# A change to a kernel

A Trainium2 kernel in Tile. Each change is traced through the code before it is run; then its result is given, and at the end why.

## The inputs

From the reference program:

~~~python
D_MODEL = 1024
BATCH = 1
SEQ = 2048
DEPTH = 1
CHUNK = 64
QBLOCK = 128
HEAD_DIM = 64
MIX_WIDTH = D_MODEL
A_HEADS = 4
A_WIDTH = A_HEADS * 2 * HEAD_DIM
B_HEADS = 8
B_WIDTH = B_HEADS * HEAD_DIM
IN_WIDTH = 6 * 512
D_FF = ((8 * D_MODEL // 3 + 255) // 256) * 256
PLE_DIM = 256
ROPE_THETA = 10000.0
LN_EPS = 1e-5
DEEPNORM_ALPHA = (2.0 * DEPTH) ** 0.25
DEEPNORM_BETA = (8.0 * DEPTH) ** -0.25
kernel_name = "hymba_diff_stickbreak_deepnorm_encoder"
_first_inputs = setup_inputs
_narrow_inputs = setup_inputs
~~~

The reference program's inputs, by name, type and shape:

~~~text
x: float32 [1, 2048, 1024]
p: float32 [1, 1, 2048, 256]
ln_emb_g: float32 [1024]
ln_emb_b: float32 [1024]
w_in: float32 [1, 1024, 3072]
lam_q1: float32 [1, 64]
lam_k1: float32 [1, 64]
lam_q2: float32 [1, 64]
lam_k2: float32 [1, 64]
subln_g: float32 [1, 128]
w_out: float32 [1, 1024, 1024]
ln1_g: float32 [1, 1024]
ln1_b: float32 [1, 1024]
w_ffn_gate: float32 [1, 1024, 2816]
w_ffn_up: float32 [1, 1024, 2816]
w_ffn_down: float32 [1, 2816, 1024]
ln2_g: float32 [1, 1024]
ln2_b: float32 [1, 1024]
w_ple_gate: float32 [1, 1024, 1024]
b_ple_gate: float32 [1, 1024]
w_ple_proj: float32 [1, 256, 1024]
ln3_g: float32 [1, 1024]
ln3_b: float32 [1, 1024]
~~~

## The kernel

This version passes the check below. Parts that the changes do not touch are left out, as marked.

~~~python
import math
from contextlib import ExitStack
import numpy as np
import concourse.bass as bass
import concourse.tile as tile
from concourse import mybir
from concourse.masks import make_identity
F32 = mybir.dt.float32
F32R = mybir.dt.float32r
BF16 = mybir.dt.bfloat16
AF = mybir.ActivationFunctionType
ALU = mybir.AluOpType
AX = mybir.AxisListType
PSUM = bass.MemoryType.PSUM
DRAM = bass.MemoryType.DRAM
S = 2048
D = 1024
KT = D // 128
FF = 2816
NF = FF // 128
PLE = 256
TG = 512
NTG = S // TG
EPS = 1e-5
ALPHA = 2.0 ** 0.25
NEG = -1e30
# ... lines 27 to 33 stand in the diff
        self.sizes = dict((id(p), n) for p, n in pools)
        self.i = 0
    def tile(self, shape, dtype, name, tag):
        p = self.slots[self.i % len(self.slots)]
        self.i += 1
        return p.tile(shape, dtype, name=name, tag=tag, bufs=self.sizes[id(p)])
class Order:
    def __init__(self, tc):
        self.tc = tc
    def after(self, later, earlier):
        self.tc.add_manual_dep(later, earlier, mybir.DependencyInfo(
            mybir.DependencyClass.NoSync, mybir.DependencyReason.DATA), reason="Order")
    def traced(self, since):
        res = []
# ... lines 48 to 55 left out
class Pace(Order):
    def __init__(self, tc, share, slack):
        super().__init__(tc)
        self.share, self.slack = share, slack
        self.marks, self.end = [], 0.0
        self.at, self.n = 0.0, 0
    def lead(self, g):
        for c in g:
            self.end += c
            self.marks.append((self.end, self.last()))
    def fill(self, g):
        last = self.last()
        for c in g:
            pos = self.share * (self.at - self.slack)
            new = self.traced(last)
            last = new[0].name if new else last
            while self.n < len(self.marks) - 1 and self.marks[self.n + 1][0] <= pos:
                self.n += 1
            if pos > 0:
                for i in new:
                    self.after(i, self.marks[self.n][1])
            self.at += c
class Tables(Order):
# ... lines 79 to 92 stand in the diff
    nc = tc.nc
    vec, act, pe, pool, sync = nc.vector, nc.scalar, nc.tensor, nc.gpsimd, nc.sync
    def f(t):
        return t.bitcast(F32)
    def pools(es, side="left"):
        return lambda n, bufs, **kw: es.enter_context(
            tc.tile_pool(name=n, bufs=bufs, reuse_waits="tile", side=side, **kw))
    const = ctx.enter_context(tc.tile_pool(name="const", bufs=1))
    dram = ctx.enter_context(tc.tile_pool(name="scratch", bufs=1, space=DRAM))
    h0_d = dram.tile([S, D], F32, name="h0_d")
    qA_d = dram.tile([8, 2, 64, S], F32, name="qA_d")
    kA_d = dram.tile([8, 2, 64, S], F32, name="kA_d")
    qB_d = dram.tile([8, 2, 64, S], F32, name="qB_d")
    kB_d = dram.tile([8, 2, 64, S], F32, name="kB_d")
# ... lines 107 to 112 stand in the diff
    vec.tensor_copy(identb, ident)
    maskA = const.tile([128, 64], BF16, name="maskA")
# ... lines 115 to 126 left out
    scrap = const.tile([128, 1], F32, name="scrap")
    neglam = const.tile([128, 1], F32, name="neglam")
    gs2 = const.tile([128, 1], F32, name="gs2")
    with tc.tile_pool(name="lamp", bufs=1) as lp:
# ... lines 131 to 134 left out
        vec.tensor_tensor(out=pr, in0=lam[:, 0:4:2], in1=lam[:, 1:4:2], op=ALU.mult)
        sm = lp.tile([128, 2], F32, name="sm")
        vec.tensor_reduce(out=sm, in_=pr, axis=AX.X, op=ALU.add)
        ee = lp.tile([128, 2], F32, name="ee")
        act.activation(out=ee, in_=sm, func=AF.Exp)
        vec.tensor_tensor(out=neglam, in0=ee[:, 1:2], in1=ee[:, 0:1], op=ALU.subtract)
        vec.tensor_scalar(out=neglam, in0=neglam, scalar1=-LAM_INIT, scalar2=None, op0=ALU.add)
        gcol = lp.tile([128, 1], F32, name="gcol")
        sync.dma_start(out=gcol, in_=a["subln_g"])
        vec.tensor_scalar(out=gs2, in0=gcol, scalar1=(1.0 - LAM_INIT) * RS, scalar2=None, op0=ALU.mult)
    pl = pools(ctx)
    rp, wpa, hp0 = pl("raw", 3), pl("wa", 5), pl("hT", 8)
    acc, gu, att, avp = (pl(n, b, space=PSUM) for n, b in (("acc", 2), ("gu", 2), ("att", 3), ("avp", 1)))
    four = Ring((acc, 2), (gu, 2))
    tables = Tables(tc, scrap, epst)
    def bank(p, shape, name):
        return p.tile(shape, F32, name=name, tag="bank")
    def mm3(ps, lh, ll, rh, rl, first, last):
        pe.matmul(ps, lh, rh, start=first, stop=False)
        pe.matmul(ps, lh, rl, start=False, stop=False)
        pe.matmul(ps, ll, rh, start=False, stop=last)
    def split(src, hi, lo, lo_eng=None, scale=None):
        if scale is None:
            act.activation(out=hi, in_=src, func=AF.Copy)
            (lo_eng or vec).tensor_tensor(out=lo, in0=src, in1=f(hi), op=ALU.subtract)
        else:
            act.activation(out=hi, in_=src, func=AF.Copy, scale=scale)
            (lo_eng or vec).scalar_tensor_tensor(out=lo, in0=src, scalar=scale, in1=f(hi),
                                                 op0=ALU.mult, op1=ALU.subtract)
    def load_gb(gp, *names):
        res = []
        for name in names:
            row = []
            for i in range(2):
                t = gp.tile([128, 512], F32, name="gb", tag="gb")
                sync.dma_start(out=t, in_=a[name][:, 512 * i:512 * i + 512].to_broadcast([128, 512]))
                row.append(t)
            res.append(row)
        return res
    hs = [slice(0, 512), slice(512, 1024)]
    def layer_norm(sp, src, dst, g, b):
        st = sp.tile([128, 2, 6], F32, name="st", tag="st")
        for j in range(2):
            vec.bn_stats(out=st[:, j], in_=src[:, hs[j]])
        mv = sp.tile([128, 2], F32, name="mv", tag="mv")
        vec.bn_aggr(out=mv, in_=st)
        rstd = sp.tile([128, 2], F32, name="rstd", tag="rstd")
        pool.tensor_tensor(out=rstd[:, 1:2], in0=mv[:, 1:2], in1=epst, op=ALU.add)
        pool.tensor_tensor(out=rstd[:, 0:1], in0=rstd[:, 1:2], in1=mhalf[:, 0:1], op=ALU.pow)
        for j in range(2):
            vec.scalar_tensor_tensor(out=src[:, hs[j]], in0=src[:, hs[j]], scalar=mv[:, 0:1], in1=g[j],
                                     op0=ALU.subtract, op1=ALU.mult)
# ... lines 187 to 194 stand in the diff
                pe.transpose(ps[:, 128 * j:128 * j + 128], src_tiles[j][:, 128 * k:128 * k + 128], ident)
# ... lines 196 to 202 stand in the diff
        sync.dma_start(out=raw, in_=src)
        w = wp.tile([128, 2] + n, F32R, name="w", tag=tag)
        split(raw, w[:, 0], w[:, 1], lo_eng=pool)
        return w
# ... lines 207 to 212 stand in the diff
            s = min(st, key=lambda s: s[3] + (1 - s[3]) * s[2] / s[1])
            try:
                cost = next(s[0])
                s[2] += cost
# ... lines 217 to 290 stand in the diff
        es_, ls = {}, {}
        for m in (1, 0):
            qt = kp.tile([128, 2, QG], F32R, name="qt", tag="qt", bufs=4)
            for r in range(2):
                sync.dma_start(out=f(qt[64 * r:64 * r + 64]),
# ... lines 296 to 303 stand in the diff
                sync.dma_start(out=f(kt), in_=kA_d[2 * h + m, :, :, k0:k0 + 512].rearrange("s d t -> (s d) t"))
# ... lines 305 to 311 stand in the diff
                    if diag:
                        pe.matmul(ps[:, w - 64:w], identb, maskA, start=False, stop=True)
                    e0 = k0 % 1024
                    vec.tensor_scalar(out=es_[m, t][k0 // 1024][:, e0:e0 + w], in0=ps[:, :w], scalar1=-1.0,
                                      scalar2=mx[t][:, i - 1:i] if i else 3.0e38, op0=ALU.mult, op1=ALU.min,
                                      accum_out=mx[t][:, i:i + 1])
                    yield w * 2 / 2400
            for t in range(2):
# ... lines 320 to 326 stand in the diff
                    l = l[:, 2:3]
                ls[m, t] = l[:, 0:1]
        l0s = sp.tile([128, 2], F32, name="l0s", tag="l0s")
        for t in range(2):
            r = sp.tile([128, 1], F32, name="r", tag="r")
            vec.reciprocal(out=r, in_=ls[1, t])
            vec.scalar_tensor_tensor(out=r, in0=ls[0, t], scalar=neglam, in1=r, op0=ALU.mult, op1=ALU.mult)
            vec.tensor_scalar(out=l0s[:, t:t + 1], in0=ls[0, t], scalar1=RS, scalar2=None, op0=ALU.mult)
            for i, (e0, e1) in enumerate(zip(es_[0, t], es_[1, t])):
                ks = slice(0, min(nk[t] - 1024 * i, 1024))
# ... lines 337 to 349 stand in the diff
                    if i + u <= q0 // 128 + j:
                        k = i + u
                        pe.transpose(ps[:, u, 128 * j:128 * j + 128],
                                     ws[j][k // 8][:, 128 * (k % 8):128 * (k % 8) + 128], ident)
# ... lines 354 to 361 left out
        for i in range(0, last + 1, 2):
# ... lines 363 to 368 left out
            for u in range(2):
                c0 = 128 if i + u == last else 0
                mm3(av[:, c0:], vt[:, (i + u) % 4, 0], vt[:, (i + u) % 4, 1],
                    wt[:, 0, u, c0:], wt[:, 1, u, c0:], i + u == 0, i + u == last)
            yield 1.07 if i + 2 <= last else 0.64
        y = sp.tile([128, QG], F32, name="y", tag="y", bufs=2)
        act.activation(out=y, in_=av, func=AF.Copy)
# ... lines 376 to 383 stand in the diff
        vec.scalar_tensor_tensor(out=le, in0=l0s, scalar=EPS, in1=l0s, op0=ALU.mult, op1=ALU.mult)
        den = sp.tile([128, 2], F32, name="den", tag="den", bufs=2)
        vec.scalar_tensor_tensor(out=den, in0=ss, scalar=1.0 / 128.0, in1=le, op0=ALU.mult, op1=ALU.add)
# ... lines 387 to 402 stand in the diff
            if sub == 0 and u == 0:
                if c == tg:
                    qt = kp.tile([128, 2, TG], F32R, name="qt", tag="qt", bufs=2)
# ... lines 406 to 417 left out
            if u == 0:
                st[blk] = [], vt
# ... lines 420 to 426 stand in the diff
                pe.matmul(ps[:, w - 128:w], identb, maskB, start=False, stop=True)
            om = oms[rot[0] % len(oms)]
# ... lines 429 to 436 stand in the diff
            if c:
                vec.tensor_copy(out=cy[:, t:t + 1], in_=pr[:, 0:1])
            pool.tensor_tensor(out=be[:, :w], in0=be[:, :w], in1=pr[:, 1:w + 1], op=ALU.mult)
            st[blk][0].append(be)
            return w * 2 / 2400
# ... lines 442 to 448 stand in the diff
                for j in range(u if cut else 0, 2):
                    i = 2 * p + u
                    pe.transpose(pt[:, u, 128 * j:128 * j + 128], ws[j][:, 128 * i:128 * i + 128], ident)
            if cut:
                split(pt[:, 0], wt[:, 0, 0], wt[:, 1, 0])
# ... lines 454 to 457 left out
        def sums(blk, p, wt, cut):
            h, c, sub = blk
# ... lines 460 to 463 left out
            for u in range(2):
                i = 2 * p + u
                c0 = 128 if cut and u else 0
# ... lines 467 to 472 left out
        def finish(h):
# ... lines 474 to 478 left out
            r0 = 64 * (h % 2)
            sync.dma_start(out=mix_d[4 + h // 2, r0:r0 + 64, q0:q0 + TG], in_=mo)
        steps = [(blk, p) for blk in blocks for p in range(pairs(blk))]
        after = dict(zip(blocks, blocks[1:]))
# ... lines 483 to 487 left out
        for n, (blk, p) in enumerate(steps):
            first, last = p == 0, p == pairs(blk) - 1
# ... lines 490 to 500 left out
    def b_pools(es, name):
        pl = pools(es, "right")
        kp, ep, wp, sp, op, cp = (pl(name + n, b) for n, b in
                                  (("k", 2), ("e", 1), ("w", 2), ("s", 3), ("o", 1), ("c", 1)))
        oms = []
        for i in range(2):
# ... lines 507 to 577 stand in the diff
                    split(raw, t[:, 0], t[:, 1], lo_eng=pool)
                    ts.append(t)
                return lambda k, j, s: ts[k][:, s, 128 * j:128 * j + 128]
            def turn_rows(src, ts):
# ... lines 582 to 607 left out
            def done(g):
# ... lines 609 to 618 left out
            def load_h0(tg):
                ht = []
                for j in range(4):
                    t = tk.tile([128, D], F32, name="tok", tag="tok")
                    r0 = tg * TG + 128 * j
# ... lines 624 to 626 left out
            def out_proj(ht, x):
                for fh in range(2):
                    wide(x, "w_out", fh, lambda j, ps: add_to(ht[j][:, hs[fh]], ps, True))
            def normed(ht, name, then):
                g, b = load_gb(gp, name + "_g", name + "_b")
                for j in range(4):
                    layer_norm(sp, ht[j], ht[j], g, b)
# ... lines 634 to 641 stand in the diff
                    for kh in range(2):
                        raw = w1.tile([128, 4, 128], F32, name="w1r", tag="w1r", bufs=2)
                        sync.dma_start(out=raw, in_=a[name][m, :, 4 * kh:4 * kh + 4])
                        w = w1.tile([128, 2, 4, 128], F32R, name="w1", tag="w1")
                        split(raw, w[:, 0], w[:, 1], lo_eng=pool)
                        for k in range(4):
                            kk = 4 * kh + k
                            mm3(ps, w[:, 0, k], w[:, 1, k], hT[kk][:, 0], hT[kk][:, 1], kk == 0, kk == KT - 1)
# ... lines 650 to 673 stand in the diff
                    if m1 < NF:
                        for fh in range(2):
                            ws = [w_tile("w_ffn_down", m, fh) for m in range(m0, m1)]
                            for j in range(4):
                                yield from down(ws, fh, j)
                    else:
                        ws = [[w_tile("w_ffn_down", m, fh) for m in range(m0, m1)] for fh in range(2)]
                        for j in range(4):
                            for fh in range(2):
                                yield from down(ws[fh], fh, j)
            def load_p(tg, tp, tag):
                ts = []
                for k in range(2):
# ... lines 687 to 693 stand in the diff
                r0 = tg * TG + 128 * j
# ... lines 695 to 703 stand in the diff
                for fh in range(2):
                    gt = [fp.tile([128, 2, 512], F32, name="gt", tag="ft") for _ in range(2)]
                    gs = [gt[j // 2][:, j % 2] for j in range(4)]
                    wide(x, "w_ple_gate", fh, lambda j, ps: gate(gs[j], bg[fh], ps))
                    ws = [w_tile("w_ple_proj", k, fh) for k in range(2)]
# ... lines 709 to 711 left out
            def last(tg, h2, px, gx):
                h2T = []
                es_ = [tk.tile([128, D], F32, name="e", tag="tok") for _ in range(4)]
                for fh in range(2):
                    ws = [w_tile("w_ple_proj", k, fh) for k in range(2)]
# ... lines 717 to 720 left out
                ws = [[w_tile("w_ple_gate", k, fh) for k in range(KT)] for fh in range(2)]
                def gates(j):
                    gt = fp.tile([128, D], F32, name="gt", tag="ft")
                    for fh in range(2):
                        gate(gt[:, hs[fh]], bg[fh], done(summed(rows(h2T), ws[fh], j)))
                        gated(h2[j][:, hs[fh]], gt[:, hs[fh]], es_[j][:, hs[fh]])
                g, b = load_gb(gp, "ln3_g", "ln3_b")
                for j in range(4):
# ... lines 729 to 794 stand in the diff
def layout(inputs):
    i = {k: np.asarray(v) for k, v in inputs.items()}
    o = {"x": i["x"][0], "pT": i["p"][0, 0].T}
    for n in ("ln_emb_g", "ln_emb_b"):
        o[n] = i[n].reshape(1, D)
# ... lines 800 to 804 left out
    parts = []
# ... lines 806 to 813 left out
    o["cos"] = np.tile(np.cos(ang), (4, 1))
    o["sin"] = np.tile(np.sin(ang), (4, 1))
# ... lines 816 to 834 left out
~~~

## The check

Each version is built for the chip and then run in the instruction-level simulator with its race detector on. The run must end, and the outputs must be finite and agree with the reference within bounds. A version can fail by a data race, a semaphore race, a deadlock, NaN or inf, wrong values, a read of memory that it has not written, or a refusal by the build. The simulator fills memory that was never written with NaN and refuses most reads of bytes that still belong to an earlier tile. Tile gives a tile its slot at its first write; tiles of one tag take their slots in the order in which the code first writes them, while other ready work may be reordered; a deadlock over slots is found when the kernel is built. The race detector takes semaphore waits and drains, with what follows from them, as order. Queue order serves between TensorE's matmuls and transposes, except in the row-tile case below; on another engine it does not order a compute instruction's write after an earlier compute instruction's read, whatever the distance. It also counts as data races, when nothing orders them, two engines on one PSUM bank and 32-partition quadrant, reads included; two matmuls from different row tiles of one tiling mode into one bank and quadrant; and two Pool instructions in which different Q7 cores both read or both write the same 16 partitions, the cores being counted from each operand's start partition. A wait on an engine's compute instruction covers its earlier compute instructions. Most reads of SBUF or PSUM bytes last written under another tensor's name are refused, padding included.

## Change 1, to the kernel above

~~~diff
--- before.py
+++ after.py
@@ -27,7 +27,10 @@
 LAM_INIT = 0.8 - 0.6 * math.exp(-0.3 * 0)
 RS = 2.0 ** -11
 PE = mybir.EngineType.PE
-SH0, SL0, SWITCH, PA, PB = 0.5,60,[12,12],[(.4,10),(.6,10)],[(.3,6),(.5,6),(.3,6)]
+FIRST = ((0.8, 3.0), 4, (("b", 0, (0, 8)), ("a", 0, (0, 4)), ("a", 1, (0, 4))))
+LEADS = [((0.5, 3.0), (("b", 1, (0, 8)), ("a", 2, (0, 4)))),
+         ((0.5, 3.0), (("b", 2, (0, 8)), ("a", 3, (0, 2)))),
+         ((0.5, 3.0), (("a", 3, (2, 4)), ("b", 3, (0, 8))))]
 class Ring:
     def __init__(self, *pools):
         self.slots = [p for p, n in pools for _ in range(n)]
@@ -79,14 +82,15 @@
     def __init__(self, tc, scrap, src):
         super().__init__(tc)
         self.scrap, self.src = scrap, src
-        self.gate, self.ops = None, []
-    def switch(self, func):
-        g = self.tc.nc.scalar.activation(out=self.scrap, in_=self.src, func=func).ins
-        for i in self.ops:
-            self.after(g, i)
-        self.gate, self.ops = g.name, []
-    def run(self, **kw):
-        i = self.tc.nc.scalar.activation(**kw).ins
+        self.func, self.gate, self.ops = None, None, []
+    def run(self, func, **kw):
+        act = self.tc.nc.scalar
+        if func != self.func:
+            g = act.activation(out=self.scrap, in_=self.src, func=func).ins
+            for i in self.ops:
+                self.after(g, i)
+            self.func, self.gate, self.ops = func, g.name, []
+        i = act.activation(func=func, **kw).ins
         self.after(i, self.gate)
         self.ops.append(i.name)
 def trunk(tc, ctx, a, out):
@@ -107,6 +111,7 @@
     vA_d = dram.tile([S, 4, 2, 128], F32, name="vA_d")
     vB_d = dram.tile([S, 8, 2, 64], F32, name="vB_d")
     mix_d = dram.tile([KT, 128, S], F32, name="mix_d")
+    hT_d = dram.tile([NTG - 1, KT, 128, 2, TG], F32, name="hT_d")
     ident = const.tile([128, 128], F32, name="ident")
     make_identity(nc, ident)
     identb = const.tile([128, 128], BF16, name="identb")
@@ -187,8 +192,7 @@
         for j in range(2):
             vec.scalar_tensor_tensor(out=dst[:, hs[j]], in0=src[:, hs[j]], scalar=rstd[:, 0:1], in1=b[j],
                                      op0=ALU.mult, op1=ALU.add)
-    def to_T(hp, src_tiles):
-        res = []
+    def to_T(hp, src_tiles, res):
         for k in range(KT):
             ps = bank(att, [128, TG], "ps")
             for j in range(4):
@@ -196,7 +200,7 @@
             t = hp.tile([128, 2, TG], F32R, name="hT", tag="hT")
             split(ps, t[:, 0], t[:, 1])
             res.append(t)
-        return res
+            yield 0.44
     def load_w(wp, src, tag="w"):
         n = list(src.shape[1:])
         raw = rp.tile([128] + n, F32, name="raw", tag="raw")
@@ -207,6 +211,8 @@
     def drain(g):
         for _ in g:
             pass
+    def merge(*streams):
+        drain(merged(*streams))
     def merged(*streams):
         st = [[x[0], float(x[1]), 0.0, x[2] if len(x) > 2 else 0.0] for x in streams]
         while st:
@@ -217,74 +223,133 @@
                 yield cost
             except StopIteration:
                 st.remove(s)
-    def w_cols(wp, c, i):
-        c0 = 512 * c + 256 * i
-        ws = [load_w(wp, a["w_in"][256 * k:256 * k + 256, c0:c0 + 256].rearrange("(r p) c -> p r c", p=128))
+    def w_cols(wp, w0, n, tag="w"):
+        if n == 512:
+            return [load_w(wp, a["w_in"][128 * k:128 * k + 128, w0:w0 + n], tag) for k in range(KT)]
+        ws = [load_w(wp, a["w_in"][256 * k:256 * k + 256, w0:w0 + n].rearrange("(r p) c -> p r c", p=128), tag)
               for k in range(KT // 2)]
         return [w[:, :, r] for w in ws for r in range(2)]
-    def project(c, i, hT, tg, ws, op, cs):
+    def project(c, hT, tg, wp, op, pp, js=None, ws=None):
         c0 = tg * TG
-        def columns(m0):
-            ps = bank(four, [128, TG], "pj")
-            for k in range(KT):
-                mm3(ps, ws[k][:, 0, m0:m0 + 128], ws[k][:, 1, m0:m0 + 128], hT[k][:, 0], hT[k][:, 1],
-                    k == 0, k == KT - 1)
-                yield 0.65
-            return ps
         if c in (0, 1):
+            cs = op.tile([128, 2, TG], F32, name="cs", tag="cs", bufs=1)
+            sync.dma_start(out=cs[:, 0], in_=a["cos"][:, c0:c0 + TG])
+            sync.dma_start(out=cs[:, 1], in_=a["sin"][:, c0:c0 + TG])
             dst = qA_d if c == 0 else kA_d
-            ps = []
-            for hf in range(2):
-                ps.append((yield from columns(128 * hf)))
-            t = [op.tile([128, 2, TG], F32, name=f"rt{n}", tag="hl") for n in range(2)]
-            for n in range(2):
-                vec.tensor_tensor(out=t[n][:, 0], in0=ps[n], in1=cs[:, n], op=ALU.mult)
-                vec.tensor_tensor(out=t[1 - n][:, 1], in0=ps[n], in1=cs[:, 1 - n], op=ALU.mult)
-            pool.tensor_tensor(out=t[0][:, 0], in0=t[0][:, 0], in1=t[1][:, 0], op=ALU.subtract)
-            pool.tensor_tensor(out=t[0][:, 1], in0=t[0][:, 1], in1=t[1][:, 1], op=ALU.add)
-            for hf in range(2):
-                hl = op.tile([128, 2, TG], F32R, name="hl", tag="hl")
-                split(t[0][:, hf], hl[:, 0], hl[:, 1], scale=0.125 if c == 0 else None)
-                for s in range(2):
-                    sync.dma_start(out=dst[4 * i:4 * i + 4, s, 32 * hf:32 * hf + 32, c0:c0 + TG], in_=f(hl[:, s]))
-        elif c in (3, 4):
+            for j in js:
+                ws = ws or w_cols(wp, 512 * c + 256 * j, 256)
+                ps = []
+                for hf in range(2):
+                    p_ = bank(pp, [128, TG], "pj")
+                    m0 = 128 * hf
+                    for k in range(KT):
+                        mm3(p_, ws[k][:, 0, m0:m0 + 128], ws[k][:, 1, m0:m0 + 128],
+                            hT[k][:, 0], hT[k][:, 1], k == 0, k == KT - 1)
+                        yield 0.65
+                    ps.append(p_)
+                t = [op.tile([128, 2, TG], F32, name=f"rt{i}", tag="hl") for i in range(2)]
+                for i in range(2):
+                    vec.tensor_tensor(out=t[i][:, 0], in0=ps[i], in1=cs[:, i], op=ALU.mult)
+                    vec.tensor_tensor(out=t[1 - i][:, 1], in0=ps[i], in1=cs[:, 1 - i], op=ALU.mult)
+                pool.tensor_tensor(out=t[0][:, 0], in0=t[0][:, 0], in1=t[1][:, 0], op=ALU.subtract)
+                pool.tensor_tensor(out=t[0][:, 1], in0=t[0][:, 1], in1=t[1][:, 1], op=ALU.add)
+                for hf in range(2):
+                    hl = op.tile([128, 2, TG], F32R, name="hl", tag="hl")
+                    split(t[0][:, hf], hl[:, 0], hl[:, 1], scale=0.125 if c == 0 else None)
+                    for s in range(2):
+                        sync.dma_start(out=dst[4 * j:4 * j + 4, s, 32 * hf:32 * hf + 32, c0:c0 + TG],
+                                       in_=f(hl[:, s]))
+            return
+        if c in (3, 4):
             dst = qB_d if c == 3 else kB_d
-            for m in range(2):
-                ps = yield from columns(128 * m)
-                hl = op.tile([128, 2, TG], F32R, name="hl", tag="hl")
-                split(ps, hl[:, 0], hl[:, 1], scale=0.125 if c == 3 else None)
-                h = 4 * i + 2 * m
-                for s in range(2):
-                    sync.dma_start(out=dst[h:h + 2, s, :, c0:c0 + TG], in_=f(hl[:, s]))
-        else:
-            nh, hd, dst = (2, 128, vA_d) if c == 2 else (4, 64, vB_d)
+            for j in range(2):
+                ws = w_cols(wp, 512 * c + 256 * j, 256)
+                for m in range(2 * j, 2 * j + 2):
+                    p_ = bank(pp, [128, TG], "pj")
+                    m0 = 128 * (m % 2)
+                    for k in range(KT):
+                        mm3(p_, ws[k][:, 0, m0:m0 + 128], ws[k][:, 1, m0:m0 + 128],
+                            hT[k][:, 0], hT[k][:, 1], k == 0, k == KT - 1)
+                        yield 0.65
+                    hl = op.tile([128, 2, TG], F32R, name="hl", tag="hl")
+                    split(p_, hl[:, 0], hl[:, 1], scale=0.125 if c == 3 else None)
+                    for s in range(2):
+                        sync.dma_start(out=dst[2 * m:2 * m + 2, s, :, c0:c0 + TG], in_=f(hl[:, s]))
+            return
+        nh, hd, dst, n = (4, 128, vA_d, 512) if c == 2 else (4, 64, vB_d, 256)
+        for i in range(512 // n):
+            if n == 256:
+                ws = w_cols(wp, 512 * c + n * i, n)
             for j in range(4):
-                ps = bank(four, [128, 256], "pj")
+                p_ = bank(pp, [128, n], "pj")
                 t0 = 128 * j
                 for k in range(KT):
-                    mm3(ps, hT[k][:, 0, t0:t0 + 128], hT[k][:, 1, t0:t0 + 128], ws[k][:, 0], ws[k][:, 1],
-                        k == 0, k == KT - 1)
-                    yield 0.325
+                    mm3(p_, hT[k][:, 0, t0:t0 + 128], hT[k][:, 1, t0:t0 + 128],
+                        ws[k][:, 0], ws[k][:, 1], k == 0, k == KT - 1)
+                    yield 0.65 * n / 512
                 hl = op.tile([128, nh, 2, hd], F32R, name="hl", tag="hl")
-                split(ps.rearrange("p (h e) -> p h e", h=nh), hl[:, :, 0], hl[:, :, 1])
-                sync.dma_start(out=dst[c0 + t0:c0 + t0 + 128, nh * i:nh * i + nh], in_=f(hl))
+                split(p_.rearrange("p (h e) -> p h e", h=nh), hl[:, :, 0], hl[:, :, 1])
+                sync.dma_start(out=dst[c0 + t0:c0 + t0 + 128, 4 * i:4 * i + 4], in_=f(hl))
+    def stage_embed(hp, op):
+        with ExitStack() as es:
+            pl = pools(es, "right")
+            hx, xp, sp, gp, w1, w4 = (pl(n, b) for n, b in (("e_h", 4), ("e_x", 4), ("e_s", 4), ("e_g", 4),
+                                                            ("e_w", 8), ("e_w4", 4)))
+            hp = Ring((hp, 8), (hx, 4))
+            gb = []
+            def embed(tg):
+                tiles = []
+                for j in range(4):
+                    r0 = tg * TG + j * 128
+                    ht = xp.tile([128, D], F32, name="ht", tag="ht")
+                    sync.dma_start(out=ht, in_=a["x"][r0:r0 + 128])
+                    if not gb:
+                        gb.extend(load_gb(gp, "ln_emb_g", "ln_emb_b"))
+                    layer_norm(sp, ht, ht, *gb)
+                    sync.dma_start(out=h0_d[r0:r0 + 128], in_=ht)
+                    tiles.append(ht)
+                return tiles
+            wres = {}
+            def chunks(tg, hT, cs):
+                for c in cs:
+                    if c not in wres:
+                        wres[c] = w_cols(w1 if c == 2 else w4, 512 * c, 512 if c == 2 else 256, f"w{c}")
+                    yield from project(c, hT, tg, None, op, four, (0,), wres[c])
+            def turn(tg, tiles, hT):
+                yield from to_T(hp, tiles, hT)
+                for k in range(KT):
+                    if tg:
+                        sync.dma_start(out=hT_d[tg - 1, k], in_=f(hT[k]))
+            hT = []
+            drain(turn(NTG - 1, embed(NTG - 1), hT))
+            for tg in range(NTG - 1, -1, -1):
+                if tg:
+                    tiles = embed(tg - 1)
+                drain(chunks(tg, hT, (0, 1)))
+                nxt = []
+                if tg:
+                    merge((chunks(tg, hT, (2,)), 20.8), (turn(tg - 1, tiles, nxt), 3.5))
+                    hT = nxt
+                else:
+                    drain(chunks(tg, hT, (2,)))
+            return hT
     QG = 256
-    def group_a(tg, kp, ep, e1p, wp, sp):
+    def group_a(tg, heads, kp, ep, e1p, wp, sp, sc, tp):
         pend = tail = nt = None
-        for h in range(4):
+        for h in range(*heads):
             for qg in (2 * tg, 2 * tg + 1):
                 box = []
-                gens = [(scores_a(h, qg, box, kp, ep, e1p, sp), 4 * (qg * 2 + 1.5) * 128 * 2 / 2400 + 0.2)]
+                gens = [(scores_a(h, qg, box, kp, ep, e1p, sp, sc), 4 * (qg * 2 + 1.5) * 128 * 2 / 2400 + 0.2)]
                 if pend:
                     gens.append(pend)
                 if tail:
-                    gens.append((tail_a(*tail, sp), 1.0, 0.05))
+                    gens.append((tail_a(*tail, sp, tp), 1.0, 0.05))
                 yield from merged(*gens)
                 tail, nt = nt, []
-                pend = (sums_a(h, qg, box, nt, kp, wp, sp), (qg + 1) * 1.07, 0.25)
-        yield from merged(pend, (tail_a(*tail, sp), 1.0, 0.05))
-        yield from tail_a(*nt, sp)
-    def scores_a(h, qg, box, kp, ep, e1p, sp):
+                pend = (sums_a(h, qg, box, nt, kp, wp, sp, tp), (qg + 1) * 1.07, 0.25)
+        yield from merged(pend, (tail_a(*tail, sp, tp), 1.0, 0.05))
+        yield from tail_a(*nt, sp, tp)
+    def scores_a(h, qg, box, kp, ep, e1p, sp, sc):
         q0 = qg * QG
         nk = [q0 + 128, q0 + 256]
         parts = range(0, nk[1], 512)
@@ -296,8 +361,7 @@
                                in_=qA_d[2 * h + m, :, :, q0:q0 + QG].rearrange("s d t -> d s t"))
             mx = []
             for t in range(2):
-                es_[m, t] = [(e1p if m else ep).tile([128, 1024], F32, name="e", tag="hT" if m else "e",
-                                                     bufs=4) for _ in range(0, nk[t], 1024)]
+                es_[m, t] = [(e1p if m else ep)() for _ in range(0, nk[t], 1024)]
                 mx.append(sp.tile([128, 4], F32, name="mx", tag="mx"))
             for i, k0 in enumerate(parts):
                 kt = kp.tile([128, 512], F32R, name="kt", tag="kt", bufs=4)
@@ -305,7 +369,7 @@
                 for t in range(2):
                     w = min(512, nk[t] - k0)
                     diag = k0 + w == nk[t]
-                    ps = bank(att, [128, 512], "ps")
+                    ps = bank(sc, [128, 512], "ps")
                     ks, qs = kt[:, :w], slice(128 * t, 128 * t + 128)
                     pe.matmul(ps[:, :w], qt[:, 0, qs], ks, start=True, stop=False)
                     pe.matmul(ps[:, :w], qt[:, 1, qs], ks, start=False, stop=not diag)
@@ -320,7 +384,7 @@
                 l = sp.tile([128, 3], F32, name="l", tag="l")
                 for i, e in enumerate(es_[m, t]):
                     e = e[:, :min(nk[t] - 1024 * i, 1024)]
-                    tables.run(out=e, in_=e, func=AF.Exp, scale=-1.0, bias=mx[t][:, len(parts) - 1:len(parts)],
+                    tables.run(AF.Exp, out=e, in_=e, scale=-1.0, bias=mx[t][:, len(parts) - 1:len(parts)],
                                accum_out=l[:, i:i + 1])
                 if len(es_[m, t]) > 1:
                     vec.tensor_tensor(out=l[:, 2:3], in0=l[:, 0:1], in1=l[:, 1:2], op=ALU.add)
@@ -337,13 +401,13 @@
                 vec.tensor_scalar(out=e1[:, ks], in0=e1[:, ks], scalar1=r, scalar2=None, op0=ALU.mult)
                 pool.tensor_tensor(out=e0[:, ks], in0=e0[:, ks], in1=e1[:, ks], op=ALU.add)
         box.extend((es_[0, 0], es_[0, 1], l0s))
-    def sums_a(h, qg, box, tail, kp, wp, sp):
+    def sums_a(h, qg, box, tail, kp, wp, sp, tp):
         q0 = qg * QG
         ws, l0s = box[:2], box[2]
         av = bank(avp, [128, QG], "av")
         last = q0 // 128 + 1
         def turned(i):
-            ps = bank(att, [128, 2, QG], "pt")
+            ps = bank(tp, [128, 2, QG], "pt")
             wt = wp.tile([128, 2, 2, QG], F32R, name="wt", tag="wt", bufs=2)
             for u in range(2):
                 for j in range(2):
@@ -376,8 +440,8 @@
         sq = sp.tile([128, QG], F32, name="sq", tag="sq", bufs=1)
         act.activation(out=sq, in_=av, func=AF.Square, scale=RS)
         tail.extend((h, q0, y, sq, l0s))
-    def tail_a(h, q0, y, sq, l0s, sp):
-        ss = bank(att, [128, 2], "ss")
+    def tail_a(h, q0, y, sq, l0s, sp, tp):
+        ss = bank(tp, [128, 2], "ss")
         for t in range(2):
             pe.matmul(ss[:, t:t + 1], sq[:, 128 * t:128 * t + 128], ones, start=True, stop=True)
         le = sp.tile([128, 2], F32, name="le", tag="le", bufs=2)
@@ -387,16 +451,16 @@
         rst = sp.tile([128, 2], F32, name="rst", tag="rst", bufs=2)
         pool.tensor_tensor(out=rst, in0=den, in1=mhalf[:, 0:2], op=ALU.pow)
         yield 0.5
-        rb = bank(att, [128, QG], "rb")
+        rb = bank(tp, [128, QG], "rb")
         for t in range(2):
             pe.transpose(rb[:, 128 * t:128 * t + 128], rst[:, t:t + 1].to_broadcast([128, 128]), ident)
         vec.scalar_tensor_tensor(out=y, in0=y, scalar=gs2, in1=rb, op0=ALU.mult, op1=ALU.mult)
         sync.dma_start(out=mix_d[h, :, q0:q0 + QG], in_=y)
         yield 0.4
     rot = [0]
-    def group_b(tg, ep, oms, sp, kp, wp, op):
+    def group_b(tg, heads, ep, oms, sp, kp, wp, op, sc, tp):
         q0 = tg * TG
-        blocks = [(h, c, sub) for h in range(8) for c in range(tg, -1, -1) for sub in range(2)]
+        blocks = [(h, c, sub) for h in range(*heads) for c in range(tg, -1, -1) for sub in range(2)]
         st = {}
         def scores(blk, u):
             h, c, sub = blk
@@ -420,7 +484,7 @@
             t = 2 * sub + u
             diag = c == tg
             w = 128 * (t + 1) if diag else 512
-            ps = bank(att, [128, 512], "ps")
+            ps = bank(sc, [128, 512], "ps")
             pe.matmul(ps[:, :w], qt[:, 0, 128 * t:128 * t + 128], kt[:, :w], start=True, stop=False)
             pe.matmul(ps[:, :w], qt[:, 1, 128 * t:128 * t + 128], kt[:, :w], start=False, stop=not diag)
             if diag:
@@ -429,8 +493,8 @@
             rot[0] += 1
             be = ep.tile([128, 512], F32, name="be", tag="be", bufs=6)
             pr = ep.tile([128, 513], F32, name="pr", tag="pr", bufs=2)
-            tables.run(out=om[:, 512 - w:512], in_=ps[:, :w], func=AF.Sigmoid, scale=-1.0)
-            tables.run(out=be[:, :w], in_=ps[:, :w], func=AF.Sigmoid)
+            tables.run(AF.Sigmoid, out=om[:, 512 - w:512], in_=ps[:, :w], scale=-1.0)
+            tables.run(AF.Sigmoid, out=be[:, :w], in_=ps[:, :w])
             rev = om[:, 512:511 - w if w < 512 else None:-1]
             vec.tensor_tensor_scan(out=pr[:, w::-1], data0=rev, data1=rev,
                                    initial=1.0 if diag else cy[:, t:t + 1], op0=ALU.mult, op1=ALU.bypass)
@@ -442,7 +506,7 @@
         def turned(blk, p):
             h, c, sub = blk
             ws, vt = st[blk]
-            pt = bank(att, [128, 2, 256], "pt")
+            pt = bank(tp, [128, 2, 256], "pt")
             wt = wp.tile([128, 2, 2, 256], F32R, name="wt", tag="wt")
             cut = c == tg and p == sub
             for u in range(2):
@@ -507,71 +571,25 @@
             om = cp.tile([128, 513], F32, name=f"om{i}")
             pool.memset(om[:, 512:513], 1.0)
             oms.append(om)
-        return lambda tg: group_b(tg, ep, oms, sp, kp, wp, op)
-    def a_pools(es, name):
+        return lambda tg, heads, sc, tp: group_b(tg, heads, ep, oms, sp, kp, wp, op, sc, tp)
+    def a_pools(es, name, *more):
         pl = pools(es, "right")
         kp, ep, wp, sp = pl(name + "k", 2), pl(name + "e", 4), pl(name + "w", 2), pl(name + "s", 6)
-        return lambda tg, e1p: group_a(tg, kp, ep, e1p, wp, sp)
-    def first(attend):
-        with ExitStack() as es, ExitStack() as xs:
-            pl = pools(es)
-            hx, wb, op, cp = pl("p_h", 8), pl("p_w", 5), pl("p_o", 5), pl("p_c", 2)
-            plx = pools(xs, "right")
-            xp, gp, sp = plx("x_t", 6), plx("x_g", 4), plx("x_s", 4)
-            hp, wp = Ring((hp0, 8), (hx, 8)), Ring((wpa, 5), (wb, 5))
-            gb = []
-            def embed(tg):
-                tiles = []
-                for j in range(4):
-                    r0 = tg * TG + j * 128
-                    ht = xp.tile([128, D], F32, name="ht", tag="ht")
-                    sync.dma_start(out=ht, in_=a["x"][r0:r0 + 128])
-                    if not gb:
-                        gb.extend(load_gb(gp, "ln_emb_g", "ln_emb_b"))
-                    layer_norm(sp, ht, ht, *gb)
-                    sync.dma_start(out=h0_d[r0:r0 + 128], in_=ht)
-                    tiles.append(ht)
-                return tiles
-            def tables_of(tg):
-                cs = cp.tile([128, 2, TG], F32, name="cs", tag="cs")
-                for n, name in enumerate(("cos", "sin")):
-                    sync.dma_start(out=cs[:, n], in_=a[name][:, tg * TG:tg * TG + TG])
-                return cs
-            units = [(c, i) for c in (2, 0, 1, 3, 4, 5) for i in range(2)]
-            def passes(tgs, hTs, ahead):
-                cs = [None, None]
-                queue, held = [], {}
-                for n, u in enumerate(units):
-                    queue.append((u, 0))
-                    if n + 1 >= ahead:
-                        queue.extend((v, 1) for v in units[:ahead] if n + 1 == ahead)
-                        if n + 1 > ahead:
-                            queue.append((u, 1))
-                for u, g in queue:
-                    if g == 0:
-                        held[u] = w_cols(wp, *u)
-                    if u[0] == 0 and cs[g] is None:
-                        cs[g] = tables_of(tgs[g])
-                    if hTs[g] is None:
-                        hTs[g] = to_T(hp, second[0])
-                    yield from project(*u, hTs[g], tgs[g], held[u], op, cs[g])
-            tiles = embed(0)
-            second = [embed(1)]
-            drain(passes((0, 1), [to_T(hp, tiles), None], 2))
-            tiles = embed(2)
-            second = [embed(3)]
-            hTs = [to_T(hp, tiles), to_T(hp, second[0])]
-            xs.close()
-            attend(passes((2, 3), hTs, 1))
-    def dense(group_of_a, aes):
+        n = [0]
+        def e0():
+            n[0] += 1
+            p, tag = ((ep, "e"), more[0])[n[0] % 2]
+            return p.tile([128, 1024], F32, name="e0", tag=tag)
+        def e1():
+            return more[1][0].tile([128, 1024], F32, name="e1", tag=more[1][1])
+        return lambda tg, heads, sc, tp: group_a(tg, heads, kp, e0, e1, wp, sp, sc, tp)
+    def dense(mid, rest, late):
         with ExitStack() as es:
-            pl = pools(es)
+            pl = pools(es, "right")
             hx, tk, gp, sp = pl("d_h", 4), pl("d_t", 8), pl("d_g", 4), pl("d_s", 4)
-            fp, w1, op = pl("d_f", 4), pl("d_w1", 4), pl("d_o", 2)
             wps, accs = [Ring((wpa, 5))], [acc]
-            def load_mix(tg):
-                ts = []
-                for k in range(KT):
+            def load_mix(tg, ts, ks=range(KT)):
+                for k in ks:
                     raw = rp.tile([128, TG], F32, name="mraw", tag="raw")
                     sync.dma_start(out=raw, in_=mix_d[k, :, tg * TG:tg * TG + TG])
                     t = (hx if k < 4 else hp0).tile([128, 2, TG], F32R, name="mT", tag="hT")
@@ -634,8 +652,10 @@
                     then(j)
             def norm1(h1):
                 normed(h1, "ln1", lambda j: None)
-                return to_T(hp0, h1)
-            def gate_up(m, hT, with_exp):
+                hT = []
+                drain(to_T(hp0, h1, hT))
+                return hT
+            def gate_up(m, hT):
                 pss = []
                 for name in ("w_ffn_gate", "w_ffn_up"):
                     ps = bank(gu, [128, TG], "gu")
@@ -650,24 +670,19 @@
                             yield 0.65
                     pss.append(ps)
                 sg = op.tile([128, TG], F32, name="sg", tag="sg")
-                if with_exp:
-                    tables.run(out=sg, in_=pss[0], func=AF.Exp, scale=-1.0)
-                    vec.tensor_scalar(out=sg, in0=sg, scalar1=1.0, scalar2=None, op0=ALU.add)
-                    vec.reciprocal(out=sg, in_=sg)
-                else:
-                    tables.run(out=sg, in_=pss[0], func=AF.Sigmoid)
-                vec.tensor_tensor(out=sg, in0=sg, in1=pss[0], op=ALU.mult)
-                vec.tensor_tensor(out=sg, in0=sg, in1=pss[1], op=ALU.mult)
+                act.activation(out=sg, in_=pss[0], func=AF.Tanh, scale=0.5)
+                vec.scalar_tensor_tensor(out=sg, in0=sg, scalar=1.0, in1=pss[0], op0=ALU.add, op1=ALU.mult)
+                vec.scalar_tensor_tensor(out=sg, in0=sg, scalar=0.5, in1=pss[1], op0=ALU.mult, op1=ALU.mult)
                 ft = fp.tile([128, 2, TG], F32R, name="ft", tag="ft")
                 split(sg, ft[:, 0], ft[:, 1])
                 return ft
-            def ffn(h1, hT, cuts, with_exp=False):
+            def ffn(h1, hT, cuts):
                 fts = {}
                 end = cuts[-1]
                 for m0, m1 in zip(cuts, cuts[1:]):
                     for m in range(m0, min(m1 + 1, end)):
                         if m not in fts:
-                            fts[m] = yield from gate_up(m, hT, with_exp)
+                            fts[m] = yield from gate_up(m, hT)
                     def down(ws, fh, j):
                         ps = yield from summed(lambda i, j, s: fts[m0 + i][:, s, 128 * j:128 * j + 128], ws, j)
                         add_to(h1[j][:, hs[fh]], ps, m0 == 0)
@@ -687,7 +702,7 @@
                     raw = rp.tile([128, TG], F32, name="praw", tag="raw")
                     sync.dma_start(out=raw, in_=a["pT"][128 * k:128 * k + 128, tg * TG:tg * TG + TG])
                     t = tp.tile([128, 2, TG], F32R, name="pT", tag=tag)
-                    split(raw, t[:, 0], t[:, 1], lo_eng=pool)
+                    split(raw, t[:, 0], t[:, 1], scale=0.5)
                     ts.append(t)
                 return lambda k, j, s: ts[k][:, s, 128 * j:128 * j + 128]
             def store(tg, ht, j):
@@ -695,9 +710,9 @@
                 sync.dma_start(out=out[r0:r0 + 128], in_=ht[j])
             def gate(g, bias, ps):
                 vec.tensor_tensor(out=g, in0=bias, in1=ps, op=ALU.add)
-                tables.run(out=g, in_=g, func=AF.Sigmoid)
+                act.activation(out=g, in_=g, func=AF.Tanh, scale=0.5)
             def gated(h, g, e):
-                vec.tensor_tensor(out=g, in0=g, in1=e, op=ALU.mult)
+                vec.scalar_tensor_tensor(out=g, in0=g, scalar=1.0, in1=e, op0=ALU.add, op1=ALU.mult)
                 add_to(h, g, True)
             def ple(tg, h2, x, px):
                 bg, = load_gb(gp, "b_ple_gate")
@@ -729,66 +744,88 @@
                     gates(j)
                     layer_norm(sp, h2[j], h2[j], g, b)
                     store(tg, h2, j)
+            ts = []
+            load_mix(0, ts, range(4))
+            drain(mid)
+            x = load_mix(0, ts, range(4, KT))
             h1 = load_h0(0)
-            out_proj(h1, load_mix(0))
-            hT = norm1(h1)
-            bes, group_of_b = ExitStack(), None
+            out_proj(h1, x)
+            normed(h1, "ln1", lambda j: None)
+            drain(rest)
+            late.close()
+            pl = pools(es)
+            fp, w1, op = pl("d_f", 4), pl("d_w1", 4), pl("d_o", 2)
+            hT = []
+            drain(to_T(hp0, h1, hT))
+            def parts(items):
+                kind, kes = None, ExitStack()
+                for g, tg, heads in items:
+                    if g != kind:
+                        kes.close()
+                        kes, kind = ExitStack(), g
+                        use = a_pools(kes, "da", (tk, "tok"), (hx, "hT")) if g == "a" else b_pools(kes, "db")
+                    yield from use(tg, heads, att, att)
+                kes.close()
             for tg in range(NTG):
-                if tg < 2:
-                    m = SWITCH[tg]
-                    if tg:
-                        tables.switch(AF.Exp)
-                        aes = ExitStack()
-                        group_of_a = a_pools(aes, "a3")
-                    pace = Pace(tc, *PA[tg])
-                    pace.lead(group_of_a(tg + 2, hx))
-                    pace.fill(ffn(h1, hT, range(0, m + 1, 3), True))
-                    aes.close()
-                    tables.switch(AF.Sigmoid)
-                    group_of_b = b_pools(bes, f"b{tg + 1}")
-                    pace = Pace(tc, *PB[tg])
-                    pace.lead(group_of_b(tg + 1))
-                    pace.fill(ffn(h1, hT, list(range(m, NF - 2, 3)) + [20, NF]))
-                    if tg == 0:
-                        bes.close()
-                elif tg == 2:
-                    pace = Pace(tc, *PB[tg])
-                    pace.lead(group_of_b(tg + 1))
-                    pace.fill(ffn(h1, hT, list(range(0, NF - 2, 3)) + [20, NF]))
-                    bes.close()
+                if tg + 1 < NTG:
+                    pace = Pace(tc, *LEADS[tg][0])
+                    pace.lead(parts(LEADS[tg][1]))
+                    pace.fill(ffn(h1, hT, (0, 3, 6, 9, 12, 15, 18, 20, NF)))
+                else:
                     gx = pools(es, "right")("d_gx", 2)
-                else:
                     wps[0] = Ring((wpa, 5), (pools(es, "right")("d_wx", 11), 11))
                     accs[0] = Ring((acc, 2), (att, 3))
                     px = load_p(tg, hx, "hT")
-                    drain(ffn(h1, hT, list(range(0, NF - 3, 3)) + [NF]))
+                    drain(ffn(h1, hT, (0, 3, 6, 9, 12, 15, 18, NF)))
                     last(tg, h1, px, gx)
                     break
                 h2, h2T = h1, []
-                x = load_mix(tg + 1)
+                x = load_mix(tg + 1, [])
                 h1 = load_h0(tg + 1)
                 normed(h2, "ln2", lambda j: turn_rows(h2[j], h2T))
                 out_proj(h1, x)
                 px = load_p(tg, fp, "ft")
                 hT = norm1(h1)
                 ple(tg, h2, rows(h2T), px)
-    with ExitStack() as right:
-        aes = ExitStack()
-        attention = {}
-        def attend(rest):
-            pace = Pace(tc, SH0, SL0)
-            with ExitStack() as bes:
-                tables.switch(AF.Sigmoid)
-                pace.lead(b_pools(bes, "b0")(0))
-            tables.switch(AF.Exp)
-            attention["a"] = a_pools(aes, "a")
-            with ExitStack() as es:
-                e1p = pools(es, "right")("a_f", 4)
-                for tg in range(2):
-                    pace.lead(attention["a"](tg, e1p))
-            pace.fill(rest)
-        first(attend)
-        dense(attention["a"], aes)
+    late = ExitStack()
+    pl = pools(late)
+    wpb, op = pl("wb", 2), pl("p_o", 4)
+    wp = Ring((wpa, 5), (wpb, 2))
+    hT = stage_embed(hp0, op)
+    def load_hT(tg):
+        res = []
+        for k in range(KT):
+            t = hp0.tile([128, 2, TG], F32R, name="hTq", tag="hT")
+            sync.dma_start(out=f(t), in_=hT_d[tg - 1, k])
+            res.append(t)
+        return res
+    def filler(tg, cs, pp, hT=None):
+        hT = hT or load_hT(tg)
+        for c in cs:
+            yield from project(c, hT, tg, wp, op, pp, (1,))
+    drain(filler(0, (3, 4, 5, 0, 1), four, hT))
+    units = [(tg, c) for tg in range(1, NTG) for c in ((0, 1), (3,), (4,), (5,))]
+    def fill(items, pp):
+        hT = {}
+        for tg, cs in items:
+            if tg not in hT:
+                hT = {tg: load_hT(tg)}
+            yield from filler(tg, cs, pp, hT[tg])
+    (share, slack), held, leads = FIRST
+    pace = Pace(tc, share, slack)
+    tps = Ring((gu, 2))
+    for g, tg, heads in leads:
+        pass
+    with ExitStack() as bes:
+        pace.lead(b_pools(bes, "b0")(0, (0, 8), att, gu))
+    with ExitStack() as aes:
+        ex = pools(aes, "right")("a_x", 4)
+        use = a_pools(aes, "a", (ex, "e0"), (ex, "e1"))
+        for g, tg, heads in leads[1:]:
+            pace.lead(use(tg, heads, att, gu))
+        pace.fill(fill(units[:len(units) - held], acc))
+    rest = fill(units[len(units) - held:], acc)
+    dense(iter(()), rest, late)
 _ORDER = ["x", "pT", "ln_emb_g", "ln_emb_b", "w_in", "cos", "sin", "lam_q1", "lam_k1", "lam_q2", "lam_k2",
           "subln_g", "w_out", "ln1_g", "ln1_b", "w_ffn_gate", "w_ffn_up", "w_ffn_down", "ln2_g", "ln2_b",
           "w_ple_gate", "b_ple_gate", "w_ple_proj", "ln3_g", "ln3_b"]
~~~

### Trace

1. The diff, hunk by hunk.
 - Constants: `FIRST` and `LEADS` replace the pacing constants; `FIRST` leads b0, a0, a1 and sets `held` = 4.
 - `Tables.run` takes `func` and emits the gate itself.
 - New DRAM tile `hT_d` [3, 8, 128, 2, 512].
 - `to_T` becomes a generator that fills `res`; `merge` is added.
 - `w_cols` and `project` are rewritten (`js`, `ws`, `pp`). `stage_embed` is new, with right pools e_h, e_x, e_s, e_g, e_w, e_w4.
 - `group_a` and `group_b` take `heads`, `sc`, `tp`. The e tiles come from `e0()` and `e1()`.
 - `dense` moves pools to the right and takes `mid`, `rest`, `late`; the `Tanh` form replaces the sigmoid; `load_p` scales by 0.5.
 - The tail of `trunk`: `late` pools, `load_hT`, `filler`, `units`, `fill`, the leads, then `dense`.

2. `Tables.run`. On a change of function, `self.after(g, i)` ties the gate to all earlier ops, and `self.after(i, self.gate)` ties each op to its gate. Every edge points to an instruction traced earlier, so these lines form no cycle. The dense activations use `Tanh` outside this class, which affects only how often a table is loaded.

3. `stage_embed` ring: does the returned `hT` live in e_h, which closes at the return? `Ring((hp, 8), (hx, 4))` has 12 slots. Group 3 takes i = 0..7, all hp0. Group 2 takes 8..15: four e_h, then four hp0. Group 1 takes 16..23: 16 % 12 = 4..7 are hp0 and 8..11 are e_h. Group 0 takes 24..31, or 0..7, all hp0. The returned tiles survive the close.

4. Can `merge` block? `turn` runs against 32 chunk steps of 0.65. Transpose group k=4 is traced at about step 17, and its split needs the hp0 slot of group 3's `hT[0]`, last read at step 25 (j=3, k=0). Groups k=4, 5, 6 hold the three att banks. k=7 comes near step 29 and needs k=4's bank, by which time step 25 is already traced. The `p_` of j=3 takes a gu slot freed by the rope multiplies of c=1, not by the delayed ACT splits. No cycle.

5. Space in `stage_embed`, in KiB per partition. Left: raw 6, wa 20, hT 32, wb 8, p_o 16 + 4, so 86. Right: e_h 16, e_x 16, e_g 8, e_w 32, e_w4 32, so 104. That makes 190 plus small const and statistics tiles, under about 208 but with const lines left out. In `dense` the wb and p_o pools close (`late.close()`) before d_f, d_w1 and d_o open, both on the left stack.

6. Shapes in `project`. For c = 2, ws[k] is [128, 2, 512], `p_` is [128, 512] (one bank), `hl` is [128, 4, 2, 128] and `dst[..., 0:4]` matches. For c = 5, n = 256 and i is 0, 1. For c = 0, 1 the loop is `for j in js`, and it writes `dst[4 * j:4 * j + 4, s, 32 * hf:..., c0:c0 + TG]`: js (0,) writes rows 0..3 and js (1,) writes rows 4..7.

7. Tanh algebra. `(tanh(x/2) + 1) * x * 0.5` equals x·sigmoid(x). Each VectorE instruction takes one PSUM input, within what the Trainium skill's PSUM page allows. The gate multiplies (1 + tanh) by an embedding made from p halved in `load_p`. It closes.

8. The tile functions `e0` and `e1`. `e0` alternates between "e" (4) and "tok" or "e0". In tg 2 one `scores_a` takes four `e0`, two from each; with `h1` holding four of eight tok slots, four remain, enough for two query groups in flight. `e1` takes four of hx, whose tiles of `x` were consumed by `out_proj` before. No blocked slot shows.

9. Who writes `qA_d` and `kA_d` before their first read? Writers in program order: `stage_embed` calls `project(c, hT, tg, None, op, four, (0,), wres[c])` for c = 0, 1 and tg 3..0, so rows 0..3 of every token group. Then `drain(filler(0, (3, 4, 5, 0, 1), four, hT))` writes rows 4..7 of token group 0 only, columns 0..511.

10. The next writer of rows 4..7 is `fill(units[:len(units) - held], acc)`. The units are 12, `held` is 4, and the first is (1, (0, 1)), which writes rows 4..7 at columns 512..1023. It is traced by `pace.fill`, after the loop `for g, tg, heads in leads[1:]: pace.lead(use(tg, heads, att, gu))`. Does `lead` trace lazily? Its body is `for c in g: self.end += c; self.marks.append(...)`, so it exhausts the generator at once. Both a leads are traced before any `fill`.

11. The leads by hand. ("a", 0, (0, 4)): `q0` is 0 and 256, keys up to 512, rows 2h + m = 0..7, columns below 512. Rows 0..3 come from `stage_embed` and 4..7 from the drained filler; all written. ("a", 1, (0, 4)): `qg` is 2 and 3, `q0` is 512 and 768. For h = 0, 1 the rows are 0..3, written. For h = 2, m = 1 the load `in_=qA_d[2 * h + m, :, :, q0:q0 + QG]` reads row 5, columns 512..767. Nothing earlier has written those bytes.

12. Is there another writer? The c = 0 branch of `project` is the only printed one with `dst = qA_d`, and it is called from `chunks` with (0,) and from `filler` with (1,). `filler` for tg 1 is reached only through `fill`. Tile follows the order in which the code traces accesses, so the later write becomes a write after this read. The read does not wait for it; `Pace` moreover ties the fill to the leads and not the reverse. The same holds for `kA_d` rows 4..7 at `k0` = 512.

13. Remaining places. `vA_d` is whole after `stage_embed`, since c = 2 runs over all four heads. b0 reads token group 0 only, projected by the drained filler. In `dense`, b1 and a2 read units 1 and 2, already traced, and tg 3 is drained as `rest` before any lead that needs it. `mix_d` for group 1 takes its a part from the faulty lead. The pool `gx` is used only by `last`.

14. Weighing. The ring, merge, tanh and slot questions closed. The loads of a1 for heads 2 and 3 take scratch DRAM bytes that no earlier instruction writes, and this holds on every schedule because the reads are traced first. The forecast is a read of never-written memory. If the simulator lets the DMA carry the fill, NaN in the scores would be the next symptom.

Verdict before the run: it reads memory that it has not written, or goes out of bounds (chance of passing: 4 in 100).

### Result

The version produced NaN or inf.

~~~text
NonfiniteError: qA_d_61 has 32768 nan elements, 100%
~~~

## Trying a fix

Steps 11 and 12 found it: the load of `qt` from `qA_d`, named in the message as qA_d_61, brings 64 * 2 * 256 = 32768 elements, all unwritten. Projecting unit (1, (0, 1)) before the leads supplies them and rows 4..7 of `kA_d`, while keeping the lead order.

~~~diff
--- before.py
+++ after.py
@@ -805,5 +805,6 @@
             yield from project(c, hT, tg, wp, op, pp, (1,))
     drain(filler(0, (3, 4, 5, 0, 1), four, hT))
-    units = [(tg, c) for tg in range(1, NTG) for c in ((0, 1), (3,), (4,), (5,))]
+    drain(filler(1, (0, 1), four))
+    units = [(tg, c) for tg in range(1, NTG) for c in ((0, 1), (3,), (4,), (5,))][1:]
     def fill(items, pp):
         hT = {}
~~~

Rows 4..7 at columns 512..1023 of both tensors are now traced before the a1 lead. Eleven units remain; the first seven finish groups 1 and 2, and the held four remain group 3. The extra `load_hT(1)` takes eight `hp0` slots after group 0 is projected, with no new pool. The version had already built, so slots mostly stand; a hidden race or a wrong value in `dense` is the remaining risk. Chance of passing: 85 in 100.

The patched version passed the check.

The pass confirms in the simulator that projecting (1, (0, 1)) early is enough for both `qA_d` and `kA_d`; the patched version was not run on a chip. It cures the fault. It gives up that unit as filler under the leads, and `load_hT(1)` now runs twice. Splitting the a1 lead, so that heads 2 and 3 come after that unit is filled, would be another place to mend.

## Why change 1 failed

The rule comes from the code and the check: the bytes that a read of a DRAM scratch tile takes must be written by an instruction traced before it, and in the simulator unwritten memory holds NaN. Before the change, `drain(passes((0, 1), ...))` projected token groups 0 and 1 for all heads before `attend` traced its leads.

A chip would be harmed too: by the code, the load takes whatever the DRAM scratch held, and the later write is ordered behind it.

The trace in hindsight. The cause forecast was the real one; only the reported kind differs. Steps 9 to 12 decided it.

Step 14's second symptom, "NaN in the scores would be the next symptom", hangs on an "If" that did not hold. The check stopped at the query load itself and reported NaN rather than a refused read.

The other numbers recount: 12 units with 4 held, ring positions 0..31 over 12 slots, 86 + 104 = 190 KiB, chunk step 25 for the last read of `hT[0]`.

The patched version keeps the embed ring, merge, tanh and `e0`/`e1` lines, so its pass settles those doubts in the simulator. Step 5's total rested partly on left-out const lines. Step 13's "units 1 and 2" is wrong as a name: in the code's list `units`, token groups 1 and 2 take eight entries, all filled before `dense`, and the leads b1 and a2 also read token group 0.

To carry over. When a projection is split so that some heads are written later by filler work, list for each lead the scratch rows and columns it reads, and check that their writer is traced before a `lead` that exhausts its generator at once.
